# A change to a kernel

A Trainium2 kernel in Tile for eight cores. Each change is traced through the code before it is run; then its result is given, and at the end why.

## The inputs

From the reference program:

~~~python
D_MODEL = 1024
BATCH = 1
SEQ = 512
DEPTH = 1
N_HEADS = 16
N_KV_HEADS = 2
GROUP = N_HEADS // N_KV_HEADS
HEAD_DIM = 64
WINDOW = 128
BLOCK = 128
ATTN_SCALE = 1.0 / math.sqrt(HEAD_DIM)
NEG_INF = -1e30
POOL_WINDOWS = (2, 4, 8, 16)
N_POOL_GROUPS = len(POOL_WINDOWS)
POOL_GROUP = 128
POOL_W = N_POOL_GROUPS * POOL_GROUP
Q_W = N_HEADS * HEAD_DIM
KV_W = N_KV_HEADS * HEAD_DIM
IN_W = Q_W + 2 * KV_W + POOL_W + 2 * D_MODEL
SPLITS = (Q_W, Q_W + KV_W, Q_W + 2 * KV_W, Q_W + 2 * KV_W + POOL_W, Q_W + 2 * KV_W + POOL_W + D_MODEL)
PEER_HEADS = 8
N_KEYS = 128
N_EXPERTS = N_KEYS * N_KEYS
D_KEY = 256
D_HALF = D_KEY // 2
PEER_TOPK = 16
PEER_CHUNK = 128
EPS = 1e-5
kernel_name = 'hybrid_swa_pool_peer_block'
_drawn_inputs = setup_float32
def setup_float32(seed: int = 0) -> dict:
    key = jax.random.key(0)
    ks = jax.random.split(key, 16)
    f32 = jnp.float32
    L = DEPTH
    nrm = lambda k, shape, std: jax.random.normal(k, shape, f32) * std
    return {
        'x': jax.random.normal(ks[0], (BATCH, SEQ, D_MODEL), f32),
        'ln_mix_g': 1.0 + nrm(ks[1], (L, D_MODEL), 0.05),
        'w_in': nrm(ks[2], (L, D_MODEL, IN_W), D_MODEL ** -0.5),
        'b_in': nrm(ks[3], (L, IN_W), 0.02),
        'attn_sinks': nrm(ks[4], (L, N_HEADS), 0.5),
        'w_attn_up': nrm(ks[5], (L, Q_W, D_MODEL), Q_W ** -0.5),
        'w_pool_grp': nrm(ks[6], (L, N_POOL_GROUPS, POOL_GROUP, POOL_GROUP), POOL_GROUP ** -0.5),
        'pool_scale': 1.0 + nrm(ks[7], (L, POOL_W), 0.1),
        'w_pool_up': nrm(ks[8], (L, POOL_W, D_MODEL), POOL_W ** -0.5),
        'w_o': nrm(ks[9], (L, D_MODEL, D_MODEL), D_MODEL ** -0.5),
        'ln_ffn_g': 1.0 + nrm(ks[10], (L, D_MODEL), 0.05),
        'w_query': nrm(ks[11], (L, D_MODEL, PEER_HEADS * D_KEY), D_MODEL ** -0.5),
        'sub_keys': nrm(ks[12], (L, PEER_HEADS, 2, N_KEYS, D_HALF), D_HALF ** -0.5),
        'u_experts': nrm(ks[13], (L, N_EXPERTS, D_MODEL), D_MODEL ** -0.5),
        'v_experts': nrm(ks[14], (L, N_EXPERTS, D_MODEL), PEER_HEADS ** -0.5),
        'ln_final_g': 1.0 + nrm(ks[15], (D_MODEL,), 0.05),
    }
def setup_float32(seed=0):
    import zlib
    import numpy as np
    out = dict(_drawn_inputs(seed))
    spreads = {}
    factors = {'b_in': 2.749, 'attn_sinks': 8.0}
    for name, (base, spread) in spreads.items():
        noise = np.random.default_rng([zlib.crc32(name.encode()), seed]).standard_normal(out[name].shape)
        drawn = base * np.exp(spread * noise) if base else spread * noise
        out[name] = __import__('jax').numpy.asarray(drawn.astype(out[name].dtype))
    for name, factor in factors.items():
        out[name] = (out[name] * factor).astype(out[name].dtype)
    return out
def setup_inputs():
    return {k: jnp.asarray(v).astype(jnp.bfloat16) for k, v in setup_float32(0).items()}
~~~

## The kernel

This version passes the check below. Parts that the changes do not touch are left out, as marked.

~~~python
import math
import concourse.bass as bass
from concourse import mybir
BF = mybir.dt.bfloat16
F32 = mybir.dt.float32
I32 = mybir.dt.int32
OP = mybir.AluOpType
AF = mybir.ActivationFunctionType
AX = mybir.AxisListType
G8 = [list(range(8))]
MESH = ("core_a", "core_b", "hbm")
NEG = -1.0e30
def input_shard_spec():
    return {
        "w_query": (None, None, MESH),
        "sub_keys": (None, MESH, None, None, None),
        "u_experts": (None, MESH, None),
        "v_experts": (None, MESH, None),
    }
def kernel(tc, ins, outs):
    nc = tc.nc
    out = outs[0]
    V, A, P, T, S = nc.vector, nc.scalar, nc.gpsimd, nc.tensor, nc.sync
    x = ins["x"][0]
    w_in = ins["w_in"][0]
    b_in = ins["b_in"]
    w_up = ins["w_attn_up"][0]
    w_grp = ins["w_pool_grp"][0]
    w_pup = ins["w_pool_up"][0]
    w_o = ins["w_o"][0]
    w_q = ins["w_query"][0]
    sub_keys = ins["sub_keys"][0]
    u_e = ins["u_experts"][0]
    v_e = ins["v_experts"][0]
    SYNC = mybir.DependencyInfo(mybir.DependencyClass.Sync, mybir.DependencyReason.DATA)
    def a2a(dst, src, pattern, stream, **kw):
        with tc.collective(replica_groups=G8, shared_outs=[dst], sems=1, stream=stream) as cc:
            (recv,) = cc.sems
            inc = cc.remote_dma_broadcast_einops(dst, src, remote_sem=recv, **{kw.pop("kind", "rearrange"): pattern}, **kw)
            cc.wait_inc(recv, inc, acquire=[dst])
    pid_s = S.partition_id()
    pid_v = V.partition_id()
    with tc.sbuf_pool(name="c", bufs=1) as C:
        hN = C.tile([64, 4, 2, 128], F32, name="hN")
        hR = C.tile([128, 2, 64, 4], F32, name="hR")
        gfin = C.tile([64, 256], F32, name="gfin")
        uT = C.tile([128, 16, 8, 128], BF, name="uT")
        skT = C.tile([128, 2, 128], BF, name="skT")
        xall = C.tile([128, 8, 8, 64], BF, name="xall")
        F_cm = tc.sbuf_pool(name="f", bufs=1)
        F = F_cm.__enter__()
        rG = F.tile([128, 128], BF, name="rG")
        nc.vector.memset(rG[:], 0.0)
        rA = F.tile([32, 128], BF, name="rA")
        rB = F.tile([12, 128], BF, name="rB")
        A.dma_start(out=rG[0:8, :], in_=ins["ln_mix_g"][0].rearrange("(k p) -> k p", p=128))
        xt = F.tile([128, 4, 1024], BF, name="xt")
        for t in range(4):
            S.dma_start(out=xt[:, t, :], in_=x[t * 128:(t + 1) * 128, :])
        wkv = F.tile([128, 8, 128], BF, name="wkv")
        wqz = F.tile([128, 8, 128], BF, name="wqz")
        wpz = F.tile([128, 8, 128], BF, name="wpz")
        wgt = F.tile([128, 8, 256], BF, name="wgt")
# ... lines 64 to 72 left out
        w_in3 = w_in.rearrange("(k p) n -> p k n", p=128)
        brow = uT[0:1, 11].rearrange("o k t -> o (k t)")
        gf4 = F.tile([4, 256], BF, name="gf4")
        for n_, (o, src, n) in enumerate(segs):
            S.dma_start(out=o, in_=w_in3[:, :, bass.ds(src, n)])
            if n_ == 1:
                S.dma_start(out=rA[0:30, :], in_=b_in[0].rearrange("(k p) -> k p", p=128))
                S.dma_start(out=rA[30:32, :].rearrange("h (s d) -> h s d", s=2), in_=b_in[0, 1024:1280].rearrange("(s h d) -> h s d", s=2, h=2))
                S.dma_start(out=brow[0:1, 512:528], in_=ins["attn_sinks"][0:1, :])
            if n_ == 2:
                S.dma_start(out=brow[0:1, 0:512].rearrange("o (a b) -> o a b", a=4), in_=b_in[0:1, bass.ds(grp * 128 + 1280, 128)].unsqueeze(1).to_broadcast([1, 4, 128]))
            if n_ == 3:
                S.dma_start(out=rB[8:12, :], in_=ins["pool_scale"][0].rearrange("(k p) -> k p", p=128))
                S.dma_start(out=rB[0:8, :], in_=ins["ln_ffn_g"][0].rearrange("(k p) -> k p", p=128))
        wg = F.tile([128, 128], BF, name="wg")
        S.dma_start(out=wg[:], in_=w_grp[bass.ds(grp, 1), :, :].rearrange("o p n -> (o p) n"))
        wau = F.tile([128, 8, 1024], BF, name="wau")
# ... lines 90 to 92 left out
        wpu = F.tile([128, 4, 1024], BF, name="wpu")
        S.dma_start(out=wpu[:], in_=w_pup.rearrange("(k p) n -> p k n", p=128))
        xo = F.tile([64, 1024], BF, name="xo")
        S.dma_start(out=xo[:], in_=x[bass.ds(pid_s * 64, 64), :])
        wo = F.tile([128, 8, 1024], BF, name="wo")
        wo3 = w_o.rearrange("(k p) n -> p k n", p=128)
        held1, held2 = [], []
        S.dma_start(out=gf4[:], in_=ins["ln_final_g"].rearrange("(q f) -> q f", f=256))
        for h in range(4):
            ld = S.dma_start(out=wo[:, :, 256 * h:256 * h + 256], in_=wo3[:, :, 256 * h:256 * h + 256])
            if h == 3:
                held1.append(ld)
        u3 = u_e.rearrange("(i p) d -> p i d", p=128)
        uns = []
        def u_load(b):
            un = C.tile([128, 2, 1024], BF, name="uv", bufs=8)
            uns.append(un)
            return S.dma_start(out=un[:], in_=u3[:, 2 * b:2 * b + 2, :])
        sk = F.tile([128, 2, 128], BF, name="sk")
        held1.append(S.dma_start(out=sk[:], in_=sub_keys[0].rearrange("s k d -> k s d")))
        held1.append(u_load(0))
        held1.append(u_load(1))
        wq = C.tile([128, 8, 256], BF, name="wq")
        held1.append(u_load(2))
        held1.append(S.dma_start(out=wq[:], in_=w_q.rearrange("(k p) n -> p k n", p=128)))
        held2.append(u_load(3))
        held2.append(u_load(4))
        held2.append(u_load(5))
        held2.append(u_load(6))
        held2.append(u_load(7))
        EN = mybir.EngineType
        with tc.psum_pool(name="pf", bufs=1) as PF:
            ms1 = tc.manual_schedule(engines={EN.PE, EN.DVE, EN.Activation, EN.Pool})
            ms1.__enter__()
            def zt(dtype=F32):
                return PF.tile([128, 512], F32, name="z", tag="z", bufs=4)
            def tt_(shape):
                return PF.tile(shape, BF, name="t", tag="t", bufs=2)
            def smt(shape, dt=F32):
                return PF.tile(shape, dt, name="sm", tag="sm", bufs=1)
            ones_bf = C.tile([128, 128], BF, name="ones_bf")
            P.memset(ones_bf[:], 1.0)
            wide = uT[:, 12, 0:4, :].rearrange("p k t -> p (k t)")
            V.memset(wide, 0.0)
            id_bf = C.tile([128, 128], BF, name="id_bf")
            P.affine_select(id_bf[:], ones_bf[:], [[-1, 128]], OP.is_equal, 0.0, base=0, channel_multiplier=1)
            nhalf = C.tile([128, 1], F32, name="nhalf")
            P.memset(nhalf[:], -0.5)
            def warm(n):
                wps = smt([128, 512])
                for _ in range(n):
                    T.matmul(wps[:], ones_bf[:], wide, start=True, stop=True)
            kT = F.tile([128, 640], BF, name="kT")
            V.memset(kT[:, 0:128], 0.0)
            vk = F.tile([128, 5, 192], BF, name="vk")
            V.memset(vk[:], 0.0)
            qz = F.tile([128, 2, 512], BF, name="qz")
            V.memset(qz[:], 0.0)
            w4 = F.tile([128, 4], F32, name="w4")
            for j, w in enumerate((2, 4, 8, 16)):
                P.memset(w4[:, j:j + 1], float(w))
            dio = F.tile([128, 128], F32, name="dio")
            P.iota(dio[:], [[1, 128]], base=0, channel_multiplier=-1, allow_small_or_imprecise_dtypes=True)
            tio = F.tile([128, 128], F32, name="tio")
            P.iota(tio[:], [[1, 128]], base=1, channel_multiplier=0, allow_small_or_imprecise_dtypes=True)
            pms = F.tile([128, 3, 128], BF, name="pms")
            invs = F.tile([128, 512], F32, name="invs")
            def pool_consts():
                gv = pid_v // 2
                wcol = F.tile([128, 2], F32, name="wcol")
                V.tensor_copy(wcol[:, 0:1], w4[:, bass.ds(gv, 1)])
                V.tensor_scalar(wcol[:, 1:2], wcol[:, 0:1], -128.0, None, OP.add)
                cnt = F.tile([128, 128], F32, name="cnt")
                V.tensor_scalar(cnt[:], tio[:], wcol[:, 0:1], None, OP.min)
                V.tensor_scalar(pms[:, 0, :], dio[:], wcol[:, 1:2], None, OP.is_lt)
                lt = F.tile([128, 128], F32, name="lt")
# ... lines 169 to 172 left out
            def pool_consts2(cnt, wcol):
                dg = F.tile([128, 128], BF, name="dg")
                P.tensor_tensor(dg[:], cnt[:], id_bf[:], OP.mult)
                P.tensor_tensor(pms[:, 2, :], pms[:, 1, :], dg[:], OP.subtract)
                dg2 = F.tile([128, 128], BF, name="dg2")
                P.tensor_tensor(dg2[:], id_bf[:], wcol[:, 0:1].to_broadcast([128, 128]), OP.mult)
                P.tensor_tensor(pms[:, 1, :], pms[:, 1, :], dg2[:], OP.subtract)
                P.tensor_copy(invs[:, 16:512], invs[:, 15:16].to_broadcast([128, 496]))
            xnT = F.tile([128, 8, 512], BF, name="xnT")
# ... lines 182 to 187 left out
            def sq(t):
                ss = F.tile([128, 1], F32, name="ss", bufs=4)
                if True:
                    junk = F.tile([128, 1024], BF, name="junk", tag="junk", bufs=1)
                    A.activation(junk[:], xt[:, t, :], AF.Square, accum_out=ss[:])
                else:
                    V.scalar_tensor_tensor(uT[:, 15].rearrange("p k t -> p (k t)"), xt[:, t, :], 1.0, xt[:, t, :], OP.mult, OP.mult, accum_out=ss[:])
                ms = F.tile([128, 1], F32, name="ms", bufs=4)
                P.tensor_scalar(ms[:], ss[:], 1.0 / 1024, 1e-5, OP.mult, OP.add)
                rss[t] = F.tile([128, 1], F32, name="rs", bufs=4)
                P.tensor_tensor(rss[t][:], ms[:], nhalf[:], OP.pow)
            def xn_(t):
                xns[t] = F.tile([128, 1024], BF, name="xn", tag="xn", bufs=3)
                if t == 3:
                    A.activation(xns[t][:], xt[:, t, :], AF.Copy, scale=rss[t][:])
                else:
                    V.tensor_scalar(xns[t][:], xt[:, t, :], rss[t][:], None, OP.mult)
            def xT_(t):
                tp = tt_([128, 8, 128])
                for k in range(8):
                    T.transpose(tp[:, k, :], xns[t][:, k * 128:(k + 1) * 128], id_bf[:])
                xns[t] = tp
            def ev(t):
                V.tensor_tensor(xnT[:, :, t * 128:(t + 1) * 128], xns[t][:], gB, OP.mult)
            gcols = F.tile([128, 32], BF, name="gcols")
            gcols2 = F.tile([128, 12], BF, name="gcols2")
            cB = F.tile([128, 5], F32, name="cB")
            sink = F.tile([128, 2], F32, name="sink")
            nsink = F.tile([128, 2], F32, name="nsink")
            sink16 = F.tile([128, 16], F32, name="sink16")
            gffn = gcols2[:, 0:8]
            pscf = cB[:, 4:5]
            def cols2():
                gq_ = smt([128, 12], BF)
                T.transpose(gq_[:], rB[:], id_bf[0:12, 0:12])
                V.tensor_copy(gcols2[:], gq_[:])
            def cols():
                gq_ = smt([128, 32], BF)
                T.transpose(gq_[:], rA[:], id_bf[0:32, 0:32])
                V.tensor_copy(gcols[:], gq_[:])
                V.tensor_copy(cB[:, 1:2], gcols[:, bass.ds(pid_v // 4 + 30, 1)])
                V.tensor_copy(cB[:, 0:1], gcols[:, bass.ds(pid_v, 1)])
            def sinks():
                sps = smt([128, 16])
                T.matmul(sps[:], ones_bf[0:1, :], brow[0:1, 512:528], start=True, stop=True)
                V.tensor_copy(sink16[:], sps[:])
                V.tensor_copy(sink[:], sink16[:, bass.ds(pid_v * 2, 2)])
                V.tensor_scalar(nsink[:], sink[:], -1.0, None, OP.mult)
# ... lines 236 to 238 left out
            for j in range(2):
                gp_ = PF.tile([128, 512], F32, name="z", tag="z", bufs=4)
                T.matmul(gp_[:], rG[:], sel8[:, 4 * j:4 * j + 4, :].rearrange("p k n -> p (k n)"), start=True, stop=True)
                gps_.append(gp_)
            def zk_quarter(t):
                for k in range(8):
                    T.matmul(zk0[:, t * 128:(t + 1) * 128], wkv[:, k, :], xnT[:, k, t * 128:(t + 1) * 128], start=(k == 0), stop=(k == 7))
            def gB_ev(j):
                V.tensor_copy(gB[:, 4 * j:4 * j + 4, :].rearrange("p k n -> p (k n)"), gps_[j][:])
# ... lines 248 to 256 left out
            zk0 = PF.tile([128, 512], F32, name="z", tag="z", bufs=4)
# ... lines 258 to 266 left out
            mask = F.tile([128, 256], BF, name="mask")
# ... lines 268 to 270 left out
            mask2 = F.tile([128, 2, 2, 256], BF, name="mask2")
# ... lines 272 to 277 left out
            ones_f = C.tile([128, 128], F32, name="ones_f")
            P.memset(ones_f[:], 1.0)
            id_f = C.tile([128, 128], F32, name="id_f")
            P.affine_select(id_f[:], ones_f[:], [[-1, 128]], OP.is_equal, 0.0, base=0, channel_multiplier=1)
            io7 = C.tile([128, 256], I32, name="io7")
            P.iota(io7[:], [[0, 2], [1, 128]], base=0, channel_multiplier=0)
            iob = C.tile([128, 128, 16], BF, name="iob")
            P.iota(iob[:], [[1, 128], [0, 16]], base=0, channel_multiplier=0, allow_small_or_imprecise_dtypes=True)
            bones = C.tile([64, 16, 4], F32, name="bones")
# ... lines 287 to 289 left out
            rep = C.tile([4, 16, 4], BF, name="rep")
            P.affine_select(rep[:], ones_bf[0:4, 0:64].rearrange("p (a b) -> p a b", b=4), [[0, 16], [-1, 4]], OP.is_equal, 0.0, base=0, channel_multiplier=1)
            ms1.__exit__(None, None, None)
            ms2 = tc.manual_schedule(engines={EN.PE, EN.DVE, EN.Activation})
            ms2.__enter__()
            def zhalf(w, h):
                ps = zt()
                for k in range(8):
                    T.matmul(ps[:, 0:256], w[:, k, :], xnT[:, k, 256 * h:256 * h + 256], start=(k == 0), stop=(k == 7))
                return ps
            vT = F.tile([128, 512], BF, name="vT")
            vps = tt_([128, 4, 64])
            def kv_ev(h, ps):
                so_ = slice(128 + 256 * h, 384 + 256 * h)
                A.activation(kT[0:64, so_], ps[0:64, 0:256], AF.Identity, bias=cB[0:64, 1:2])
                A.activation(kT[64:128, so_], ps[0:64, 0:256], AF.Identity, bias=cB[0:64, 1:2])
            def v_ev(h, ps):
                V.tensor_scalar(vT[64:128, 256 * h:256 * h + 256], ps[64:128, 0:256], cB[64:128, 1:2], None, OP.add)
            def q_ev(h, ps):
                sl = slice(256 * h, 256 * h + 256)
                A.activation(qz[0:64, 0, sl], ps[0:64, 0:256], AF.Identity, bias=cB[0:64, 0:1])
                A.activation(qz[64:128, 1, sl], ps[64:128, 0:256], AF.Identity, bias=cB[64:128, 0:1])
            def v_T(h):
                for b in (2 * h, 2 * h + 1):
                    T.transpose(vps[:, b, :], vT[64:128, b * 128:(b + 1) * 128], id_bf[64:128, 64:128])
            id2 = F.tile([128, 128], BF, name="id2")
            bh = F.tile([128, 4], F32, name="bh")
            def small_cols():
                cols2()
                V.tensor_copy(cB[:, 2:4], gcols[:, bass.ds(pid_v * 2 + 14, 2)])
                V.tensor_copy(cB[:, 4:5], gcols2[:, bass.ds(pid_v // 2 + 8, 1)])
                V.tensor_scalar(id2[:], id_bf[:], 2.0, None, OP.mult)
                V.tensor_scalar(bh[:], cB[:, 0:4], 0.5, None, OP.mult)
            so = F.tile([128, 8, 64], BF, name="so")
            U = {}
            def a_sc(u):
                bp, h = divmod(u, 2)
                sp = zt()
                spv = sp[:].rearrange("p (b k) -> p b k", b=2)
                T.matmul(sp[:], id_bf[:], mask2[:, bp].rearrange("p b k -> p (b k)"), start=True, stop=False)
                for c in range(2):
                    b = 2 * bp + c
                    T.matmul(spv[:, c, :], qz[:, h, b * 128:(b + 1) * 128], kT[:, b * 128:b * 128 + 256], start=False, stop=(c == 1))
                U[u] = spv
            def a_mx(u):
                h = u % 2
                spv = U[u]
                mx = F.tile([128, 2], F32, name="mx", bufs=2)
                V.tensor_reduce(mx[:], spv, AX.X, OP.max)
                nm = F.tile([128, 2], F32, name="nm", bufs=4)
                V.tensor_scalar(nm[:], mx[:], -0.125, nsink[:, h:h + 1], OP.mult, OP.min)
                U[u] = (spv, nm)
            def a_exp(u):
                h = u % 2
                spv, nm = U[u]
                es = F.tile([128, 2], F32, name="es", bufs=4)
                pr = F.tile([128, 2, 256], BF, name="pr", bufs=4)
                sm = F.tile([128, 2], F32, name="sm", bufs=4)
                for c in range(2):
                    A.activation(pr[:, c, :], spv[:, c, :], AF.Exp, bias=nm[:, c:c + 1], scale=0.125, accum_out=sm[:, c:c + 1])
                A.activation(es[:], nm[:], AF.Exp, bias=sink[:, h:h + 1])
                st_ = F.tile([128, 2], F32, name="st_", bufs=4)
                P.tensor_tensor(st_[:], sm[:], es[:], OP.add)
                U[u] = (es, pr, st_)
            def a_rc(u):
                es, pr, st_ = U[u]
                rc = F.tile([128, 2], F32, name="rc", bufs=4)
                V.reciprocal(rc[:], st_[:])
                U[u] = (es, pr, rc)
            def a_nrm(u):
                es, pr, sm = U[u]
                for c in range(2):
                    V.tensor_scalar(pr[:, c, :], pr[:, c, :], sm[:, c:c + 1], None, OP.mult)
            def a_T(u):
                es, pr, sm = U[u]
                pt = tt_([128, 2, 2, 128])
                for c in range(2):
                    for kb in range(2):
                        T.transpose(pt[:, c, kb, :], pr[:, c, kb * 128:(kb + 1) * 128], id_bf[:])
                U[u] = pt
            def a_Tev(u):
                pT = F.tile([128, 2, 2, 128], BF, name="pT", bufs=4)
                V.tensor_copy(pT[:], U[u][:])
                U[u] = pT
            def a_pv(bp):
                for c in range(2):
                    b = 2 * bp + c
                    for h in range(2):
                        for kb in range(2):
                            T.matmul(ops[:, b * 128:(b + 1) * 128], vk[:, b + kb, 64 - 64 * h:192 - 64 * h], U[2 * bp + h][:, c, kb, :], start=(h == 0 and kb == 0), stop=(h == 1 and kb == 1))
            s1 = F.tile([128, 8, 3, 64], BF, name="s1")
            pzs = F.tile([128, 4, 128], BF, name="pzs")
            def p_z(t0, ps):
                if ps is None:
                    ps = PF.tile([128, 512], F32, name="ops", tag="o", bufs=1)
                    T.matmul(ps[:], ones_bf[0:1, :], brow[0:1, 0:512], start=True, stop=False)
                for t in range(t0, t0 + 2):
                    for k in range(8):
                        T.matmul(ps[:, t * 128:(t + 1) * 128], xnT[:, k, t * 128:(t + 1) * 128], wpz[:, k, :], start=False, stop=(t == 3 and k == 7))
                return ps
            def p_zev(ps):
                A.copy(pzs[:].rearrange("p a b -> p (a b)"), ps[:])
            plT = F.tile([128, 512], BF, name="plT", tag="junk", bufs=1)
            def p_band():
                pp = zt()
                U["pp"] = pp
                for t in range(4):
                    if t:
                        T.matmul(pp[:, t * 128:(t + 1) * 128], pzs[:, t - 1, :], pms[:, 0, :], start=True, stop=False)
                        T.matmul(pp[:, t * 128:(t + 1) * 128], pzs[:, t, :], pms[:, 1, :], start=False, stop=True)
                    else:
                        T.matmul(pp[:, 0:128], pzs[:, 0, :], pms[:, 2, :], start=True, stop=True)
            def p_bandev():
                V.tensor_tensor(plT[:], U["pp"][:], invs[:], OP.mult)
            def p_grp():
                yg = zt()
                T.matmul(yg[:], wg[:], plT[:], start=True, stop=True)
                A.activation(s1[:, :, 0, :], yg[:].rearrange("p (s t) -> p s t", s=8), AF.Copy, scale=pscf)
            def gate_mm(g, k0, n, ps):
                if ps is None:
                    ps = zt()
                for k in range(k0, k0 + n):
                    T.matmul(ps[:], wgt[:, k, 128 * g:128 * g + 128], xnT[:, k, :], start=(k == 0), stop=(k == 7))
                return ps
            def gate_ev(g, zg):
                A.activation(s1[:, :, 1 + g, :], zg[:].rearrange("p (s t) -> p s t", s=8), AF.Tanh, bias=bh[:, 2 + g:3 + g], scale=0.5)
            def gate(g):
                gate_ev(g, gate_mm(g, 0, 8, None))
# ... lines 418 to 460 left out
            ops = PF.tile([128, 512], F32, name="ops", tag="o", bufs=1)
            a_pv(0)
            A.copy(so[:, 0:4].rearrange("p s t -> p (s t)"), ops[:, 0:256])
            a_rc(3)
            a_Tev(2)
# ... lines 466 to 473 left out
            a_pv(1)
            last = A.copy(so[:, 4:8].rearrange("p s t -> p (s t)"), ops[:, 256:512])
            xop = tt_([128, 8, 64])
            for k in range(8):
                T.transpose(xop[:, k, :], xo[:, k * 128:(k + 1) * 128], id_bf[0:64, 0:64])
            xoT = F.tile([128, 8, 64], BF, name="xoT")
            gate_mm(1, 4, 4, zg1)
            gate_ev(1, zg1)
            ro = F.tile([128, 8, 64], BF, name="ro")
            a2a(ro[:], so[:], "R p S f -> S p R f", "f")
            r1 = F.tile([128, 8, 192], BF, name="r1")
            a2a(r1[:], s1[:].rearrange("p s a t -> p s (a t)"), "R p S f -> S p R f", "f")
            u_done = [0]
            def u_tr(n, pool=None, act=False, tag="t"):
                for _ in range(n):
                    i = u_done[0]
                    u_done[0] += 1
                    if pool is not None:
                        up = pool.tile([128, 8, 128], BF, name=tag, tag=tag, bufs=2)
                    elif tag == "t":
                        up = PF.tile([128, 8, 128], BF, name="up", tag="t", bufs=2)
                    else:
                        up = PF.tile([128, 8, 128], BF, name="up", tag="z", bufs=4)
                    for k in range(8):
                        T.transpose(up[:, k, :], uns[i // 2][:, i % 2, k * 128:(k + 1) * 128], id_bf[:])
                    if act or pool is not None or i % 2 == 0:
                        A.copy(uT[:, i, :, :], up[:])
                    else:
                        V.tensor_copy(uT[:, i, :, :], up[:])
            after = A.copy(xoT[:], xop[:])
            for ld in held1:
                tc.add_manual_dep(ld.ins, after.ins.name, SYNC, reason="loads behind the exchange")
# ... lines 506 to 508 left out
            mB = F.tile([128, 8, 64], BF, name="mB")
            mA = F.tile([128, 8, 64], BF, name="mA")
            mg = F.tile([128, 8, 64], BF, name="mg")
            hs = F.tile([128, 8, 64], BF, name="hs", tag="xn", bufs=3)
            hg = F.tile([128, 8, 64], F32, name="hg", tag="xn", bufs=3)
            for ct in range(8):
                for c in range(8):
                    T.matmul(ya[:, ct * 64:(ct + 1) * 64], wau[:, c, ct * 128:(ct + 1) * 128], ro[:, c, :], start=(c == 0), stop=(c == 7))
            for ct in range(8):
                for g in range(4):
                    T.matmul(yps[ct // 4][:, (ct % 4) * 64:(ct % 4 + 1) * 64], wpu[:, g, ct * 128:(ct + 1) * 128], r1v[:, 2 * g, 0, :], start=(g == 0), stop=(g == 3))
            for hf in range(2):
                sl = slice(4 * hf, 4 * hf + 4)
                for (dst, r0, src) in ((mA, 2 * hf, ya[:, 256 * hf:256 * hf + 256]), (mB, 4 + 2 * hf, yps[hf][:, 0:256])):
                    V.scalar_tensor_tensor(dst[:, sl].rearrange("p (c a) t -> p c a t", a=2), r1v[:, r0:r0 + 2, 1:3, :], 1.0,
                                           src.rearrange("p (c a t) -> p c a t", c=2, a=2), OP.add, OP.mult)
                V.tensor_tensor(mg[:, sl], mA[:, sl], mB[:, sl], OP.add)
            hps = [zt(), PF.tile([128, 512], F32, name="ops", tag="o", bufs=1)]
            for hf in range(2):
                T.matmul(hps[hf][:, 0:256], id2[:], xoT[:, 4 * hf:4 * hf + 4].rearrange("p c t -> p (c t)"), start=True, stop=False)
            for ch in range(2):
                for ct in range(8):
                    for c in range(4 * ch, 4 * ch + 4):
                        T.matmul(hps[ct // 4][:, (ct % 4) * 64:(ct % 4 + 1) * 64], wo[:, c, ct * 128:(ct + 1) * 128], mg[:, c, :], start=False, stop=(ct % 4 == 3 and c == 7))
            hpv = [hps[hf][:, 0:256].rearrange("p (c t) -> p c t", c=4) for hf in range(2)]
            for hf in range(2):
                A.activation(hs[:, 4 * hf:4 * hf + 4], hpv[hf], AF.Square)
            hRv = hR[:].rearrange("p a t q -> p q a t")
            for hf in range(2):
                A.mul(hRv[:, 2 * hf:2 * hf + 2], hps[hf][:, 0:256].rearrange("p (q a t) -> p q a t", q=2, a=2), 0.5)
            nps = smt([64, 1])
            for k in range(8):
                T.matmul(nps[:], hs[:, k, :], ones_bf[:, 0:1], start=(k == 0), stop=(k == 7))
            hms = F.tile([64, 1], F32, name="hms")
# ... lines 543 to 545 left out
            hrs = F.tile([64, 1], F32, name="hrs")
            P.tensor_tensor(hrs[:], hms[:], nhalf[0:64, :], OP.pow)
            dgr = F.tile([64, 64], F32, name="dgr")
            V.tensor_scalar(dgr[:], id_f[0:64, 0:64], hrs[:], None, OP.mult)
            u_tr(2, act=True)
            rb = zt()
            T.matmul(rb[:, 0:64], ones_f[0:64, :], dgr[:], start=True, stop=True)
            x2 = F.tile([128, 8, 64], BF, name="x2", tag="xn", bufs=3)
            last = V.tensor_tensor(x2[:], hg[:], rb[:, 0:64].unsqueeze(1).to_broadcast([128, 8, 64]), OP.mult)
            a2a(xall[:].rearrange("p r k t -> p r (k t)"), x2[:].rearrange("p k t -> p (k t)"), "R p f -> S p R f", "f", kind="repeat")
            for ld in held2:
                tc.add_manual_dep(ld.ins, last.ins.name, SYNC, reason="loads behind the exchange")
            skp = tt_([128, 2, 128])
            for s in range(2):
                T.transpose(skp[:, s, :], sk[:, s, :], id_bf[:])
            V.tensor_copy(skT[:], skp[:])
            gps = smt([64, 256])
            T.matmul(gps[:], rep[:].rearrange("p a b -> p (a b)"), gf4[:], start=True, stop=True)
            V.tensor_copy(gfin[:], gps[:])
            u_tr(1, tag="z")
            for m in range(4):
                hps = zt()
                for a in range(2):
                    T.transpose(hps[0:64, 128 * a:128 * a + 128], hR[:, a, 16 * m:16 * m + 16, :].rearrange("p t q -> p (t q)"), id_f[:])
                if m % 2:
                    A.copy(hN[:, m].rearrange("p a f -> p (a f)"), hps[0:64, 0:256])
                else:
                    V.tensor_copy(hN[:, m].rearrange("p a f -> p (a f)"), hps[0:64, 0:256])
            u_tr(1, tag="z")
            u_tr(1)
            u_tr(1, tag="z")
            ms2.__exit__(None, None, None)
        F_cm.__exit__(None, None, None)
        with tc.psum_pool(name="pb", bufs=1, reuse_waits="tile") as PB, tc.sbuf_pool(name="b", bufs=1, reuse_waits="tile") as B:
            v3 = v_e.rearrange("(i p) d -> p i d", p=128)
            vns = []
            def v_load(b):
                vn = C.tile([128, 2, 1024], BF, name="uv", bufs=8)
                S.dma_start(out=vn[:], in_=v3[:, 2 * b:2 * b + 2, :])
                vns.append(vn)
            def at():
                return PB.tile([128, 512], F32, name="a", tag="a", bufs=4)
            def st(shape, dt=F32):
                return PB.tile(shape, dt, name="s", tag="s", bufs=2)
            qh = B.tile([128, 2, 4, 8, 16], BF, name="qh")
            def q_half(s):
                qp = at()
                for k in range(8):
                    T.matmul(qp[:], wq[:, k, s * 128:(s + 1) * 128], xall[:, :, k, :], start=(k == 0), stop=(k == 7))
                o_, i_ = qh[:, s].rearrange("p m r t -> p r m t"), qp[:].rearrange("p (r m t) -> p r m t", r=8, m=4)
                if s == 0:
                    V.tensor_copy(o_, i_)
                else:
                    A.copy(o_, i_)
            gl = B.tile([128, 16, 512], BF, name="gl")
            glv = gl[:].rearrange("p i (r m t) -> p i r m t", r=8, m=4)
            def u_tile(i):
                ap = at()
                for k in range(8):
                    T.matmul(ap[:], uT[:, i, k, :], xall[:, :, k, :], start=(k == 0), stop=(k == 7))
                A.activation(gl[:, i, :], ap[:], AF.Gelu)
            def scores(m):
                ps = st([128, 2, 128])
                for s in range(2):
                    T.matmul(ps[:, s, :], qh[:, s, m].rearrange("p r t -> p (r t)"), skT[:, s, :], start=True, stop=True)
                pk = B.tile([128, 2, 128], I32, name="pk", bufs=4)
                V.scalar_tensor_tensor(pk[:], ps[:].bitcast(I32), -128, io7[:].rearrange("p (s k) -> p s k", s=2), OP.bitwise_and, OP.bitwise_or)
                return pk
            def topk(m, pk):
                pkf = pk[:].bitcast(F32)
                top = B.tile([128, 2, 16], F32, name="top", bufs=2)
                tmp = B.tile([128, 2, 128], F32, name="tmp", bufs=2)
                for s in range(2):
                    V.max(top[:, s, 0:8], pkf[:, s, :])
                for s in range(2):
                    V.match_replace(tmp[:, s, :], top[:, s, 0:8], pkf[:, s, :], -3.0e38)
                for s in range(2):
                    V.max(top[:, s, 8:16], tmp[:, s, :])
                ti = top[:].bitcast(I32)
                ij = B.tile([128, 2, 16], I32, name="ij", bufs=2)
                V.tensor_scalar(ij[:, 0, :], ti[:, 0, :], 127, 7, OP.bitwise_and, OP.logical_shift_left)
                V.tensor_scalar(ij[:, 1, :], ti[:, 1, :], 127, None, OP.bitwise_and)
                cs = B.tile([128, 100], F32, name="cs", bufs=2)
                ci = B.tile([128, 100], I32, name="ci", bufs=2)
                for (dst, src, op) in ((cs, top, OP.add), (ci, ij, OP.bitwise_or)):
                    for (o, a0, na, nb) in ((0, 0, 4, 16), (64, 4, 12, 3)):
                        V.tensor_tensor(dst[:, o:o + na * nb].rearrange("p (a b) -> p a b", a=na),
                                        src[:, 0, a0:a0 + na].unsqueeze(2).to_broadcast([128, na, nb]),
                                        src[:, 1, 0:nb].unsqueeze(1).to_broadcast([128, na, nb]), op)
                cp = B.tile([128, 100], I32, name="cp", bufs=2)
                V.scalar_tensor_tensor(cp[:], cs[:].bitcast(I32), -16384, ci[:], OP.bitwise_and, OP.bitwise_or)
                cpf = cp[:].bitcast(F32)
                fin = B.tile([128, 16], F32, name="fin", bufs=2)
                tmp2 = B.tile([128, 100], F32, name="tmp2", bufs=2)
                V.max(fin[:, 0:8], cpf)
                nm = B.tile([128, 1], F32, name="nm2", bufs=2)
                V.match_replace(tmp2[:], fin[:, 0:8], cpf, -3.0e38)
                V.tensor_scalar(nm[:], fin[:, 0:1], -0.5, None, OP.mult)
                V.max(fin[:, 8:16], tmp2[:])
                th = B.tile([128, 16], F32, name="th", bufs=2)
                A.activation(th[:], fin[:], AF.Tanh, bias=nm[:], scale=0.5)
                fi = fin[:].bitcast(I32)
                se = B.tile([128, 2, 16], I32, name="se", bufs=2)
                V.tensor_scalar(se[:, 0, :], fi, 7, 127, OP.logical_shift_right, OP.bitwise_and)
                V.tensor_scalar(se[:, 1, :], fi, 127, None, OP.bitwise_and)
                sel = B.tile([128, 3, 16], BF, name="sel", bufs=2)
                V.tensor_copy(sel[:, 0:2, :], se[:])
                dn = B.tile([128, 16], F32, name="dn", bufs=2)
                V.tensor_scalar(dn[:], th[:], -1.0, 1.0, OP.mult, OP.add)
                V.reciprocal(dn[:], dn[:])
                ee = B.tile([128, 16], F32, name="ee", bufs=2)
                es = B.tile([128, 1], F32, name="es2", bufs=2)
                V.scalar_tensor_tensor(ee[:], th[:], 1.0, dn[:], OP.add, OP.mult, accum_out=es[:])
                V.reciprocal(es[:], es[:])
                V.tensor_scalar(sel[:, 2, :], ee[:], es[:], None, OP.mult)
                sr = B.tile([16, 3, 8, 16], BF, name="sr", bufs=2)
                a2a(sr[:], sel[:], "R (S t) a k -> S t a R k", "sel")
                return sr
            def g_onehots(m, sr):
                sp = st([128, 3, 16], BF)
                for a in range(3):
                    T.transpose(sp[:, a, :], sr[:, a].rearrange("p r k -> p (r k)"), id_bf[0:16, 0:16])
                sc = B.tile([128, 3, 16], BF, name="sc", bufs=2)
                V.tensor_copy(sc[:], sp[:])
                oi = B.tile([128, 128, 16], BF, name="oi", bufs=2)
                wj = B.tile([128, 128, 16], BF, name="wj", bufs=2)
                def row(a):
                    return sc[:, a, :].unsqueeze(1).to_broadcast([128, 128, 16])
                V.tensor_tensor(wj[:], iob[:], row(1), OP.is_equal)
                V.tensor_tensor(oi[:], iob[:], row(0), OP.is_equal)
                V.tensor_tensor(wj[:], wj[:], row(2), OP.mult)
                return oi, wj
            gst = {}
            def g_part(m, oi, wj, qs):
                if m not in gst:
                    gst[m] = B.tile([128, 8, 16, 16], BF, name="gs", bufs=2)
                gsv = gst[m][:].rearrange("p s i t -> p t (s i)")
                for q in qs:
                    gp = PB.tile([128, 4, 128], F32, name="g", tag="g", bufs=2)
                    for tt in range(4):
                        t = 4 * q + tt
                        T.matmul(gp[:, tt, :], wj[:, :, t], oi[:, :, t], start=True, stop=True)
                    A.copy(gsv[:, 4 * q:4 * q + 4, :], gp[:])
            def g_send(m):
                gr = B.tile([128, 8, 256], BF, name="gr", bufs=2)
                a2a(gr[:], gst[m][:].rearrange("p s i t -> p s (i t)"), "R p S f -> S p R f", "g")
                return gr
            hhs = {}
            def hh_part(m, gr, i0, n):
                if m not in hhs:
                    hhs[m] = B.tile([128, 16, 8, 16], BF, name="hh", bufs=2)
                V.tensor_tensor(hhs[m][:, i0:i0 + n], glv[:, i0:i0 + n, :, m, :],
                                gr[:].rearrange("p r (i t) -> p i r t", i=16)[:, i0:i0 + n], OP.mult)
            vps_ = {}
            def v_mm(m, d, i0, n):
                if i0 == 0:
                    vps_[m, d] = at()
                yp_ = vps_[m, d]
                for i in range(i0, i0 + n):
                    T.matmul(yp_[:], hhs[m][:, i].rearrange("p r t -> p (r t)"), vns[i // 2][:, i % 2, d * 512:(d + 1) * 512], start=(i == 0), stop=(i == 15))
            def v_ev(m, d, ys):
                yp_ = vps_[m, d]
                if d == 0:
                    A.copy(ys[:, 0:512], yp_[:])
                else:
                    V.tensor_copy(ys[:, 512:768], yp_[:, 0:256])
                    A.copy(ys[:, 768:1024], yp_[:, 256:512])
            def y_send(m, ys):
                yr = B.tile([64, 8, 256], BF, name="yr", bufs=2)
                a2a(yr[:], ys[:], "R (S t) (q f) -> S (t q) R f", "y", sizes={"q": 4, "t": 16})
                return yr
            TS = {}
            def tail_a(m, yr):
                zp = B.tile([64, 256], F32, name="zsum", bufs=1)
                V.tensor_reduce(zp[:], yr[:].rearrange("p r f -> p f r"), AX.X, OP.add)
                z = B.tile([64, 256], F32, name="zz", bufs=2)
                V.tensor_tensor(z[:], zp[:], hN[:, m].rearrange("p a f -> p (a f)"), OP.add)
                jk = B.tile([64, 256], BF, name="jk", bufs=2)
                ss = B.tile([64, 1], F32, name="ss3", bufs=2)
                A.activation(jk[:], z[:], AF.Square, accum_out=ss[:])
                zg = B.tile([64, 256], F32, name="zg", bufs=2)
                V.tensor_tensor(zg[:], z[:], gfin[:], OP.mult)
                TS[m] = (zg, ss)
            def tail_b(m):
# ... lines 730 to 732 left out
                ms = B.tile([64, 1], F32, name="ms3", bufs=2)
                V.tensor_scalar(ms[:], bp[:], 1e-5, None, OP.add)
                rs = B.tile([64, 1], F32, name="rs3", bufs=2)
                P.tensor_tensor(rs[:], ms[:], nhalf[0:64, 0:1], OP.pow)
                oo = B.tile([64, 256], BF, name="oo", bufs=2)
                V.tensor_scalar(oo[:], zg[:], rs[:], None, OP.mult)
                og = B.tile([64, 8, 256], BF, name="og", bufs=2)
                a2a(og[:], oo[:], "R p f -> S p R f", "o", kind="repeat")
                S.dma_start(out=out[0].flatten().rearrange("(r m p f) -> m p r f", r=8, m=4, p=64)[m], in_=og[:])
            pmt = B.tile([128, 16], I32, name="pmt")
            P.iota(pmt[:], [[-1, 16]], base=128, channel_multiplier=1)
            selq = B.tile([128, 4, 16, 4], BF, name="selq")
            P.memset(selq[:], 0.0)
            def last_consts():
                V.tensor_scalar(pmt[:], pmt[:], 15, None, OP.bitwise_and)
                for q in range(4):
                    V.tensor_scalar(selq[:, q, :, q], pmt[:], 0, None, OP.is_equal)
            def v_quarter(ys, c0):
                ps = at()
                for i in range(16):
                    T.matmul(ps[:, 0:256], hhs[3][:, i].rearrange("p r t -> p (r t)"), vns[i // 2][:, i % 2, c0:c0 + 256], start=(i == 0), stop=(i == 15))
                A.copy(ys[:, c0:c0 + 256], ps[:, 0:256])
            yr3 = B.tile([128, 1024], BF, name="yr3")
            def y3_send(ys, c0, n):
                a2a(yr3[:, c0:c0 + n], ys[:, c0:c0 + n], "R (S t) f -> S (R t) f", "y")
            def last_tail():
                zp = st([64, 256])
                T.matmul(zp[:], id_f[0:64, 0:64], hN[:, 3].rearrange("p a f -> p (a f)"), start=True, stop=False)
                bp = st([64, 1])
                for q in range(4):
                    T.matmul(zp[:], selq[:, q].rearrange("p t q -> p (t q)"), yr3[:, 256 * q:256 * q + 256], start=False, stop=(q == 3))
                jk = B.tile([64, 256], BF, name="jk", bufs=2)
                ss = B.tile([64, 1], F32, name="ss3", bufs=2)
                A.activation(jk[:], zp[:], AF.Square, accum_out=ss[:])
                T.matmul(bp[:], bones[:].rearrange("p a b -> p (a b)"), ss[:], start=True, stop=True)
                ms = B.tile([64, 1], F32, name="ms3", bufs=2)
                V.tensor_scalar(ms[:], bp[:], 1e-5, None, OP.add)
                rs = B.tile([64, 1], F32, name="rs3", bufs=2)
                P.tensor_tensor(rs[:], ms[:], nhalf[0:64, 0:1], OP.pow)
                oo = B.tile([64, 256], BF, name="oo", bufs=2)
                V.scalar_tensor_tensor(oo[:], zp[:], rs[:], gfin[:], OP.mult, OP.mult)
                og = B.tile([64, 8, 256], BF, name="og", bufs=2)
                a2a(og[:], oo[:], "R p f -> S p R f", "o", kind="repeat")
                S.dma_start(out=out[0].flatten().rearrange("(r m p f) -> m p r f", r=8, m=4, p=64)[3], in_=og[:])
            with tc.manual_schedule(engines={EN.PE, EN.DVE, EN.Activation}):
                def ut(tag="g"):
                    if u_done[0] < 16:
                        u_tr(1, PB, tag=tag)
# ... lines 781 to 786 left out
                u_tile(1)
                ut()
                sr0 = topk(0, pk0)
                u_tile(2)
                ut()
                pk2 = scores(2)
                pk3 = scores(3)
                u_tile(3)
                ut()
                sr1 = topk(1, pk1)
                oh0 = g_onehots(0, sr0)
                u_tile(4)
                ut()
                u_tile(5)
                ut()
                u_tile(6)
                ut()
# ... lines 804 to 806 left out
                u_tile(7)
                ut("s")
                g_part(0, *oh0, (2, 3))
                gr0 = g_send(0)
                u_tile(8)
                ut("s")
                u_tile(9)
                ut("s")
                u_tile(10)
                ut("s")
                g_part(1, *oh1, (0, 1))
                sr3 = topk(3, pk3)
# ... lines 819 to 836 left out
                ys0 = B.tile([128, 1024], BF, name="ys", bufs=2)
# ... lines 838 to 848 left out
                for m in range(1, 4):
                    ys = B.tile([128, 1024], BF, name="ys", bufs=2)
# ... lines 851 to 871 left out
~~~

## The check

Each version is built for the chip and then run in the instruction-level simulator with its race detector on. The run must end, and the outputs must be finite and agree with the reference within bounds. A version can fail by a data race, a semaphore race, a deadlock, NaN or inf, wrong values, a read of memory that it has not written, or a refusal by the build. The simulator fills memory that was never written with NaN and refuses most reads of bytes that still belong to an earlier tile. Tile gives a tile its slot at its first write; tiles of one tag take their slots in the order in which the code first writes them, while other ready work may be reordered; a deadlock over slots is found when the kernel is built.

## Change 1, to the kernel above

~~~diff
--- before.py
+++ after.py
@@ -4,6 +4,7 @@
 BF = mybir.dt.bfloat16
 F32 = mybir.dt.float32
 I32 = mybir.dt.int32
+F32R = mybir.dt.float32r
 OP = mybir.AluOpType
 AF = mybir.ActivationFunctionType
 AX = mybir.AxisListType
@@ -38,6 +39,8 @@
             (recv,) = cc.sems
             inc = cc.remote_dma_broadcast_einops(dst, src, remote_sem=recv, **{kw.pop("kind", "rearrange"): pattern}, **kw)
             cc.wait_inc(recv, inc, acquire=[dst])
+    def dcol(k):
+        return slice(256 * (k // 2) + k % 2, 256 * (k // 2) + 256, 2)
     pid_s = S.partition_id()
     pid_v = V.partition_id()
     with tc.sbuf_pool(name="c", bufs=1) as C:
@@ -52,7 +55,7 @@
         rG = F.tile([128, 128], BF, name="rG")
         nc.vector.memset(rG[:], 0.0)
         rA = F.tile([32, 128], BF, name="rA")
-        rB = F.tile([12, 128], BF, name="rB")
+        rB = F.tile([4, 384], BF, name="rB")
         A.dma_start(out=rG[0:8, :], in_=ins["ln_mix_g"][0].rearrange("(k p) -> k p", p=128))
         xt = F.tile([128, 4, 1024], BF, name="xt")
         for t in range(4):
@@ -82,8 +85,8 @@
             if n_ == 2:
                 S.dma_start(out=brow[0:1, 0:512].rearrange("o (a b) -> o a b", a=4), in_=b_in[0:1, bass.ds(grp * 128 + 1280, 128)].unsqueeze(1).to_broadcast([1, 4, 128]))
             if n_ == 3:
-                S.dma_start(out=rB[8:12, :], in_=ins["pool_scale"][0].rearrange("(k p) -> k p", p=128))
-                S.dma_start(out=rB[0:8, :], in_=ins["ln_ffn_g"][0].rearrange("(k p) -> k p", p=128))
+                S.dma_start(out=rB[:, 256:384], in_=ins["pool_scale"][0].rearrange("(k p) -> k p", p=128))
+                S.dma_start(out=rB[:, 0:256], in_=ins["ln_ffn_g"][0].rearrange("(k p) -> k p", p=256))
         wg = F.tile([128, 128], BF, name="wg")
         S.dma_start(out=wg[:], in_=w_grp[bass.ds(grp, 1), :, :].rearrange("o p n -> (o p) n"))
         wau = F.tile([128, 8, 1024], BF, name="wau")
@@ -114,12 +117,22 @@
         held1.append(u_load(1))
         wq = C.tile([128, 8, 256], BF, name="wq")
         held1.append(u_load(2))
-        held1.append(S.dma_start(out=wq[:], in_=w_q.rearrange("(k p) n -> p k n", p=128)))
-        held2.append(u_load(3))
-        held2.append(u_load(4))
-        held2.append(u_load(5))
-        held2.append(u_load(6))
-        held2.append(u_load(7))
+        held1.append(S.dma_start(out=wq[:].rearrange("p (k a) n -> p k (a n)", a=2), in_=w_q.rearrange("(k p a) n -> p k (a n)", p=128, a=2)))
+        def ua(b):
+            return uT[:, 2 * b:2 * b + 2].rearrange("p i k t -> p i (k t)")
+        def u_stage(b):
+            held2.append(S.dma_start(out=ua(b), in_=u3[:, 2 * b:2 * b + 2, :]))
+        def u_move(b):
+            un = C.tile([128, 2, 1024], BF, name="uv", bufs=8)
+            uns.append(un)
+            S.dma_start(out=un[:].bitcast(F32), in_=ua(b).bitcast(F32))
+        u_stage(3)
+        u_stage(4)
+        for b in range(5, 8):
+            u_move(b - 2)
+            u_stage(b)
+        u_move(6)
+        u_move(7)
         EN = mybir.EngineType
         with tc.psum_pool(name="pf", bufs=1) as PF:
             ms1 = tc.manual_schedule(engines={EN.PE, EN.DVE, EN.Activation, EN.Pool})
@@ -218,9 +231,12 @@
             gffn = gcols2[:, 0:8]
             pscf = cB[:, 4:5]
             def cols2():
-                gq_ = smt([128, 12], BF)
-                T.transpose(gq_[:], rB[:], id_bf[0:12, 0:12])
-                V.tensor_copy(gcols2[:], gq_[:])
+                gq_ = smt([128, 3, 4], BF)
+                for a in range(2):
+                    T.transpose(gq_[:, a, :], rB[:, a:256:2], id_bf[0:4, 0:4])
+                T.transpose(gq_[:, 2, :], rB[:, 256:384], id_bf[0:4, 0:4])
+                V.tensor_copy(gcols2[:, 0:8].rearrange("p (k a) -> p a k", a=2), gq_[:, 0:2, :])
+                V.tensor_copy(gcols2[:, 8:12], gq_[:, 2, :])
             def cols():
                 gq_ = smt([128, 32], BF)
                 T.transpose(gq_[:], rA[:], id_bf[0:32, 0:32])
@@ -289,6 +305,8 @@
             P.affine_select(bones[:], bones[:], [[4, 16], [0, 4]], OP.is_ge, 0.0, base=3, channel_multiplier=-1)
             rep = C.tile([4, 16, 4], BF, name="rep")
             P.affine_select(rep[:], ones_bf[0:4, 0:64].rearrange("p (a b) -> p a b", b=4), [[0, 16], [-1, 4]], OP.is_equal, 0.0, base=0, channel_multiplier=1)
+            id_r = C.tile([128, 128], F32R, name="id_r")
+            P.tensor_copy(id_r[:], id_f[:])
             ms1.__exit__(None, None, None)
             ms2 = tc.manual_schedule(engines={EN.PE, EN.DVE, EN.Activation})
             ms2.__enter__()
@@ -475,7 +493,7 @@
             last = A.copy(so[:, 4:8].rearrange("p s t -> p (s t)"), ops[:, 256:512])
             xop = tt_([128, 8, 64])
             for k in range(8):
-                T.transpose(xop[:, k, :], xo[:, k * 128:(k + 1) * 128], id_bf[0:64, 0:64])
+                T.transpose(xop[:, k, :], xo[:, dcol(k)], id_bf[0:64, 0:64])
             xoT = F.tile([128, 8, 64], BF, name="xoT")
             gate_mm(1, 4, 4, zg1)
             gate_ev(1, zg1)
@@ -495,7 +513,7 @@
                     else:
                         up = PF.tile([128, 8, 128], BF, name="up", tag="z", bufs=4)
                     for k in range(8):
-                        T.transpose(up[:, k, :], uns[i // 2][:, i % 2, k * 128:(k + 1) * 128], id_bf[:])
+                        T.transpose(up[:, k, :], uns[i // 2][:, i % 2, dcol(k)], id_bf[:])
                     if act or pool is not None or i % 2 == 0:
                         A.copy(uT[:, i, :, :], up[:])
                     else:
@@ -529,7 +547,7 @@
             for ch in range(2):
                 for ct in range(8):
                     for c in range(4 * ch, 4 * ch + 4):
-                        T.matmul(hps[ct // 4][:, (ct % 4) * 64:(ct % 4 + 1) * 64], wo[:, c, ct * 128:(ct + 1) * 128], mg[:, c, :], start=False, stop=(ct % 4 == 3 and c == 7))
+                        T.matmul(hps[ct // 4][:, (ct % 4) * 64:(ct % 4 + 1) * 64], wo[:, c, dcol(ct)], mg[:, c, :], start=False, stop=(ct % 4 == 3 and c == 7))
             hpv = [hps[hf][:, 0:256].rearrange("p (c t) -> p c t", c=4) for hf in range(2)]
             for hf in range(2):
                 A.activation(hs[:, 4 * hf:4 * hf + 4], hpv[hf], AF.Square)
@@ -568,9 +586,9 @@
                 for a in range(2):
                     T.transpose(hps[0:64, 128 * a:128 * a + 128], hR[:, a, 16 * m:16 * m + 16, :].rearrange("p t q -> p (t q)"), id_f[:])
                 if m % 2:
-                    A.copy(hN[:, m].rearrange("p a f -> p (a f)"), hps[0:64, 0:256])
+                    A.copy(hN[:, m].rearrange("p a f -> p (a f)").rearrange("p (f a) -> p a f", a=2), hps[0:64, 0:256].rearrange("p (a f) -> p a f", a=2))
                 else:
-                    V.tensor_copy(hN[:, m].rearrange("p a f -> p (a f)"), hps[0:64, 0:256])
+                    V.tensor_copy(hN[:, m].rearrange("p a f -> p (a f)").rearrange("p (f a) -> p a f", a=2), hps[0:64, 0:256].rearrange("p (a f) -> p a f", a=2))
             u_tr(1, tag="z")
             u_tr(1)
             u_tr(1, tag="z")
@@ -776,8 +794,15 @@
                 S.dma_start(out=out[0].flatten().rearrange("(r m p f) -> m p r f", r=8, m=4, p=64)[3], in_=og[:])
             with tc.manual_schedule(engines={EN.PE, EN.DVE, EN.Activation}):
                 def ut(tag="g"):
-                    if u_done[0] < 16:
-                        u_tr(1, PB, tag=tag)
+                    i = u_done[0]
+                    if i >= 16:
+                        return
+                    u_done[0] += 1
+                    up = PB.tile([128, 4, 128], F32R, name=tag, tag=tag, bufs=2)
+                    un = uns[i // 2][:].bitcast(F32R)
+                    for k in range(4):
+                        T.transpose(up[:, k, :], un[:, i % 2, k * 128:(k + 1) * 128], id_r[:])
+                    A.copy(uT[:, i, :, :].rearrange("p (k a) e -> p k a e", a=2), up[:].bitcast(BF).rearrange("p k (e a) -> p k a e", a=2))
                 q_half(0)
                 q_half(1)
                 u_tile(0)
@@ -798,9 +823,9 @@
                 u_tile(4)
                 ut()
                 u_tile(5)
-                ut()
+                ut("s")
                 u_tile(6)
-                ut()
+                ut("s")
                 g_part(0, *oh0, (0, 1))
                 sr2 = topk(2, pk2)
                 oh1 = g_onehots(1, sr1)
~~~

### Trace

1. The diff, hunk by hunk.
 - `F32R` is named, and `dcol(k)` gives 128 columns at step 2.
 - `rB` goes from [12, 128] to [4, 384], and its two loads are reshaped.
 - The `wq` load regroups its rows. `u_load(3..7)` become `u_stage` (DMA from DRAM into `uT[:, 2b:2b+2]`, listed in `held2`) plus `u_move` (DMA from `uT` to a tile of tag `uv`).
 - `cols2` makes three transposes into `gq_` [128, 3, 4].
 - `id_r` is a new [128, 128] F32R tile in pool `C`, written on GpSimd.
 - `xop`, `u_tr` and the `wo` matmuls index with `dcol`.
 - The `hN` copies interleave `a` innermost.
 - `ut` makes four F32R transposes into tag `g` or `s` and one de-interleaving ScalarE copy. Two `ut()` calls become `ut("s")`.

2. `dcol`. k=0 gives 0, 2, ..., 254; k=1 gives 1, 3, ..., 255; k=7 gives 769, ..., 1023. Each has 128 columns, so position (k, p) means d = 256(k//2) + 2p + k%2. The eight slices cover all 1024 columns once and stay inside the 1024-wide row.

3. Does `rB` give the gains in that order? `rB[k, j]` = g[256k + j]. The transpose of `rB[:, a:256:2]` gives `gq_[p, a, k]` = g[256k + 2p + a]. The copy through `"p (k a) -> p a k"` puts it at column 2k+a, which is chunk 2k+a of step 2. Columns 256:384 hold pool_scale[128k + p] and land in `gcols2[:, 8:12]`, where `cB[:, 4:5]` looks them up at `pid_v // 2 + 8`. Each bf16 transpose writes four elements from a multiple of 8 bytes, so the aligned-pair rule for 2-byte transposes that the Trainium skill gives on its PSUM page is met.

4. `wq`. Row 256k + 2p + a goes to `wq[p, 2k+a, :]`, the same order. `q_half` contracts `wq[:, k]` with `xall[:, :, k, :]`, whose order comes from `xoT` and `wo[:, c, dcol(ct)]`. The rows of `wo` keep their order, and so does `mg`, so the contraction over c still pairs.

5. `hN`. `hR[p, a, t, q]` holds d = 256q + 2p + a. The transposed block has `a` outer and p inner; the copy writes flat index 2p + a. That restores the natural order within 256, as `gfin` from `gf4` and the output DMA expect. The norm in `nps` sums over all d, so its order does not matter.

6. `ut`. `un` bitcast to F32R is [128, 2, 512]; word 128k + p packs bf16 columns 256k+2p and 256k+2p+1. After the transpose, word e of `up[p, k]` holds that pair for expert e, and `"p k (e a) -> p k a e"` sends half a to chunk 2k+a. This agrees with step 2. `up` is 4·128·4 = 2048 bytes, one bank. The PSUM page of the Trainium skill says transposes write the input dtype uncast, and that ScalarE may read any dtype at element alignment. `id_r` is written on GpSimd from `id_f`, long before its first read. The skill does not say more of F32R transposes; some risk of a refusal remains.

7. `uv` slots. Tiles of the `u` blocks in code order: loads 0, 1, 2, then `u_move(3)`, `u_move(4)`, `u_move(5)`, `u_move(6)`, `u_move(7)`: eight first writes for eight slots, and `uns[3]` to `uns[7]` carry the right blocks. The printed `u_tr` calls reach six before `ms2` closes (2+1+1+1+1), so F32R reads begin about at `uns[3]`. No extra slot is claimed.

8. Where does the staging land? `u_stage(b)` writes `uT[:, 2b:2b+2]`: rows 6-7, 8-9, 10-11, 12-13, 14-15 for b = 3..7. Other users of those rows are printed: `brow = uT[0:1, 11]` is inside `ua(5)`, and `wide = uT[:, 12, 0:4, :]` is inside `ua(6)`. Can the staging and these uses coexist?

9. The code order decides the direction of the dependency. The writes of `brow` (`S.dma_start(out=brow[0:1, 512:528], ...)` and the 0:512 one) come earlier, in the `segs` loop. Then come `u_stage(5)` and `u_stage(6)`. Only afterwards, inside `ms1`, stand `V.memset(wide, 0.0)`, the warm-up matmuls that read `wide`, `sinks()` with `brow[0:1, 512:528]`, and `p_z` with `brow[0:1, 0:512]`. Tile derives RAW, WAR and WAW from the order in which instructions are traced. So `V.memset(wide)` must wait for `u_stage(6)` (WAW), and the matmul in `sinks` must wait for `u_stage(5)` (RAW). In the earlier version the first expert write to those rows was the copy in `u_tr`, traced after these uses.

10. What does `u_stage(6)` wait for? It is in `held2`, and the loop after the second exchange runs `tc.add_manual_dep(ld.ins, last.ins.name, SYNC, ...)` for each entry, with `last = V.tensor_tensor(x2[:], hg[:], rb[...]...)`. The stated reason, "loads behind the exchange", names the direction: each load waits for `last`.

11. Does `last` need `V.memset(wide)`? Both are on VectorE; `ms1` holds `V.memset(vk[:], 0.0)` behind the memset of `wide`, `a_pv(0)` on TensorE reads `vk`, and `ms2` holds the `rb` matmul, which `last` reads, behind `a_pv(0)`, so `last` is behind the memset. The loop is memset(wide) → waits for `u_stage(6)` → waits for `last` → behind memset(wide). No part of it depends on timing.

12. A second loop needs no engine order. `sinks` reads `brow`, so it waits for `u_stage(5)`; `sink16` → `sink`/`nsink` → `a_mx`, `a_exp` → `so` → `ro` → `ya` → `mg` → `hps` → `hg`/`rb` → `last`; and `u_stage(5)` waits for `last`. That closes too. Without the manual edge, `sinks` would have read expert data instead of sinks, but the edge is there.

13. Could region tracking miss the overlap? `wide` covers row 12, chunks 0 to 3, on all 128 partitions, and `ua(6)` covers rows 12 and 13 of the same tile `uT`. The addresses are static and the same bytes. `u_move` reads do not break the loop, since they come after the stages. Lines 236 to 256 and 506 to 508 are left out; no line there can move the trace position of `u_stage`, which is printed before `ms1`.

14. Weighing. The permutation of D_MODEL is carried through gains, `wq`, `wo`, `xoT`, `uT` and `hN` consistently. The staging into `uT` is the fault: it is traced ahead of the uses of `brow` and `wide`, while being held behind `last`, and both loops are certain on every schedule. An earlier refusal over the F32R operands is possible but not supported by a printed rule. The forecast is a dependency cycle, met at scheduling or as a hang.

Verdict before the run: it deadlocks (chance of passing: 5 in 100).

### Result

The version deadlocked.

~~~text
concourse.bass_interp.DeadlockException: Deadlock detected!
Core 0, ins I-150, InstDMACopy from kernel.py::105 deadlocked waiting for instruction I-660, InstTensorCopy from kernel.py::521 to complete in instruction I-150
Core 0, ins I-152, InstDMACopy from kernel.py::115 deadlocked waiting for instruction I-660, InstTensorCopy from kernel.py::521 to complete in instruction I-152
Core 0, ins I-154, InstDMACopy from kernel.py::113 deadlocked waiting for instruction I-660, InstTensorCopy from kernel.py::521 to complete in instruction I-154
Core 0, ins I-156, InstDMACopy from kernel.py::113 deadlocked waiting for instruction I-660, InstTensorCopy from kernel.py::521 to complete in instruction I-156
Core 0, ins I-156, InstDMACopy from kernel.py::113 deadlocked waiting for instruction I-154, InstDMACopy from kernel.py::113 to start in instruction I-156
Core 0, ins I-159, InstDMACopy from kernel.py::113 deadlocked waiting for instruction I-156, InstDMACopy from kernel.py::113 to start in instruction I-159
Core 0, ins I-160, InstDMACopy from kernel.py::120 deadlocked waiting for instruction I-660, InstTensorCopy from kernel.py::521 to complete in instruction I-160
Core 0, ins I-161, InstDMACopy from kernel.py::124 deadlocked waiting for instruction I-883, InstTensorTensor from kernel.py::572 to complete in instruction I-161
Core 0, ins I-162, InstDMACopy from kernel.py::124 deadlocked waiting for instruction I-883, InstTensorTensor f
~~~

## Trying a fix

Steps 9 to 12 found this. In the cut message, I-161 and I-162, line 124 (`u_stage`), wait for I-883, `last` at 572; `held1` waits for `after`, 521. The repair traces staging after `brow` and `wide` are used; moving the calls also orders it behind any unprinted early use of `uT`.

~~~diff
--- before.py
+++ after.py
@@ -127,11 +127,4 @@
             uns.append(un)
             S.dma_start(out=un[:].bitcast(F32), in_=ua(b).bitcast(F32))
-        u_stage(3)
-        u_stage(4)
-        for b in range(5, 8):
-            u_move(b - 2)
-            u_stage(b)
-        u_move(6)
-        u_move(7)
         EN = mybir.EngineType
         with tc.psum_pool(name="pf", bufs=1) as PF:
@@ -572,4 +565,11 @@
             last = V.tensor_tensor(x2[:], hg[:], rb[:, 0:64].unsqueeze(1).to_broadcast([128, 8, 64]), OP.mult)
             a2a(xall[:].rearrange("p r k t -> p r (k t)"), x2[:].rearrange("p k t -> p (k t)"), "R p f -> S p R f", "f", kind="repeat")
+            u_stage(3)
+            u_stage(4)
+            for b in range(5, 8):
+                u_move(b - 2)
+                u_stage(b)
+            u_move(6)
+            u_move(7)
             for ld in held2:
                 tc.add_manual_dep(ld.ins, last.ins.name, SYNC, reason="loads behind the exchange")
~~~

Every earlier use of `uT` now precedes the staging, so both loops open. The six printed transposes before `ms2` closes need only `uns[0]` to `uns[2]`; later ones follow the moves. The `u` blocks still make eight first writes for the eight slots of `uv`, and no space is added. The first run stopped before testing values, so the F32R transposes of packed pairs and the left-out lines remain the main risk, together with the manual edge now pointing backwards in trace order. Chance of passing: 77 in 100.

The patched version passed the check.

The run confirms that tracing the staging after `last` removes the deadlock and that the values agree; it was not a run on a chip. The patch cures the fault and keeps staging, moves and F32R reads. It gives up no printed overlap, since `held2` already waited for `last`. "The six printed transposes" are six tiles of eight transposes each.

## Why change 1 failed

The rule is Tile's own: dependencies follow trace order, so a later write or read of the same bytes waits for an earlier write (two TensorE instructions get queue order only). A manual edge adds to that order and does not replace it.

Before the change the loads in `held2` wrote `uv` tiles, not `uT`, so the same edges behind `last` closed no loop with `brow` or `wide`. The first expert write to those rows was a copy in `u_tr` or `ut`, traced after their uses.

On a chip. The build stops while the instructions are being ordered, so no program exists and nothing reaches a chip.

The trace in hindsight. The forecast of a dependency cycle was right. Steps 8 to 11 decided it: the row overlap, the trace order, the `held2` edge and the order of `last` behind the memset.

Step 9 is false in one place: it lists `p_z` among uses that stand "inside `ms1`". `p_z` is defined after `ms2.__enter__()`. It is still after the staging, so the loop stands. Step 13 counts lines 236 to 256 as left out, but lines 239 to 247 are printed; none of them names `wide` or `brow`. Step 10 calls the exchange before the `held2` loop the second; it is the third `a2a` call printed.

The calls of `warm`, `sinks` and `p_z` are in left-out lines, as are the allocation of `ya` and the writers of `hms` and `hg`. The second loop of step 12 therefore rests partly on unseen lines, and step 14 goes too far in calling both loops certain. The memset loop of step 11 is fully printed in the code. The cut message shows the waits of the held loads, among them `u_stage` on `last`, but not the wait of the memset.

The patched version keeps the F32R transposes and the `dcol` order and passes, which settles the refusal doubt of steps 6 and 14 for this check.

To carry over. When a DMA is redirected into scratch rows of a shared tile, compare its place in the code with every other use of those rows. If it is traced first and a manual edge holds it behind late work, check whether that late work depends on those uses, or stands behind them on an engine that is held in code order.
